# Second token tile's first residual moved from the Vector engine to an identity matmul and a Scalar copy, with a retimed order of the expert-down gathers

A Trainium2 kernel in raw Bass, reviewed for correctness before it was run.

## The reference

~~~python
import math
import jax
import jax.numpy as jnp
from jax import lax
import numpy as np
D_MODEL = 1024
BATCH = 1
SEQ = 256
DEPTH = 1
EPS = 1e-6
NEG_INF = -1e30
FORCE_BONUS = 1e4
NSA_HEADS = 8
NSA_KV_GROUPS = 2
NSA_HPG = NSA_HEADS // NSA_KV_GROUPS
NSA_HEAD_DIM = 64
CMP_BLOCK = 32
CMP_STRIDE = 16
CMP_HIDDEN = 128
SEL_BLOCK = 64
SEL_TOPK = 16
N_LOCAL_FORCED = 2
WINDOW = 512
SEL_Q_CHUNK = 64
Q_BLOCK = 128
MLA_HEADS = 8
MLA_Q_LORA = 256
MLA_KV_LORA = 128
MLA_NOPE_DIM = 64
MLA_ROPE_DIM = 32
MLA_V_DIM = 64
ROPE_THETA = 10000.0
PEER_HEADS = 8
PEER_N_KEYS = 128
PEER_N_EXPERTS = PEER_N_KEYS * PEER_N_KEYS
PEER_QUERY_DIM = 256
PEER_TOPK = 16
PEER_TOKEN_CHUNK = 256
NSA_Q_W = NSA_HEADS * NSA_HEAD_DIM
NSA_KV_W = NSA_KV_GROUPS * NSA_HEAD_DIM
NSA_GATE_W = 3 * NSA_HEADS
MLA_OUT_W = MLA_HEADS * MLA_V_DIM
IN_SPLITS = (NSA_Q_W, NSA_KV_W, NSA_KV_W, NSA_KV_W, NSA_KV_W, NSA_KV_W, NSA_KV_W, NSA_GATE_W,
             MLA_Q_LORA, MLA_KV_LORA, MLA_ROPE_DIM, D_MODEL, D_MODEL)
IN_WIDTH = sum(IN_SPLITS)
kernel_name = 'nsa_mla_peer_hybrid_block'
def rms_norm(x, g):
    xf = x.astype(jnp.float32)
    y = xf * lax.rsqrt(jnp.mean(xf * xf, axis=-1, keepdims=True) + EPS)
    return (y * g.astype(jnp.float32)).astype(x.dtype)
def masked_softmax(s, mask):
    s = jnp.where(mask, s.astype(jnp.float32), NEG_INF)
    m = jnp.max(s, axis=-1, keepdims=True)
    p = jnp.where(mask, jnp.exp(s - m), 0.0)
    return p / jnp.maximum(jnp.sum(p, axis=-1, keepdims=True), 1e-30)
def alibi_slopes(n):
    return 2.0 ** (-8.0 * jnp.arange(1, n + 1, dtype=jnp.float32) / n)
def rope_cos_sin(positions, dim):
    inv = ROPE_THETA ** (-jnp.arange(0, dim, 2, dtype=jnp.float32) / dim)
    ang = positions.astype(jnp.float32)[..., None] * inv
    return jnp.cos(ang), jnp.sin(ang)
def apply_rope(x, cos, sin):
    x1, x2 = jnp.split(x.astype(jnp.float32), 2, axis=-1)
    return jnp.concatenate([x1 * cos - x2 * sin, x1 * sin + x2 * cos], axis=-1)
def _to_chunks(a, axis, n):
    shp = a.shape
    a = a.reshape(shp[:axis] + (n, shp[axis] // n) + shp[axis + 1:])
    return jnp.moveaxis(a, axis, 0)
def _from_chunks(a, axis):
    a = jnp.moveaxis(a, 0, axis)
    shp = a.shape
    return a.reshape(shp[:axis] + (shp[axis] * shp[axis + 1],) + shp[axis + 2:])
def _split_columns(a, sizes):
    offsets = np.cumsum(np.array(sizes))[:-1].tolist()
    return jnp.split(a, offsets, axis=-1)
def nsa_compress(kv_heads, pos_emb, w1, w2):
    T = kv_heads.shape[2]
    nc = (T - CMP_BLOCK) // CMP_STRIDE + 1
    idx = jnp.arange(nc)[:, None] * CMP_STRIDE + jnp.arange(CMP_BLOCK)[None, :]
    blocks = kv_heads[:, :, idx, :] + pos_emb.astype(jnp.float32)
    flat = blocks.reshape(blocks.shape[:3] + (CMP_BLOCK * NSA_HEAD_DIM,))
    return jax.nn.gelu(flat @ w1.astype(jnp.float32)) @ w2.astype(jnp.float32)
def nsa_attention(q, k_cmp, v_cmp, k_sel, v_sel, k_win, v_win, gate_logits,
                  cmp_pos_k, cmp_w1_k, cmp_w2_k, cmp_pos_v, cmp_w1_v, cmp_w2_v):
    f32 = jnp.float32
    B, T, _ = q.shape
    G, HPG, dk = NSA_KV_GROUPS, NSA_HPG, NSA_HEAD_DIM
    slopes = alibi_slopes(NSA_HEADS).reshape(G, HPG)
    pos = jnp.arange(T)
    qh = q.astype(f32).reshape(B, T, G, HPG, dk).transpose(0, 2, 3, 1, 4) * (dk ** -0.5)
    def heads(a):
        return a.astype(f32).reshape(B, T, G, dk).transpose(0, 2, 1, 3)
    kc = nsa_compress(heads(k_cmp), cmp_pos_k, cmp_w1_k, cmp_w2_k)
    vc = nsa_compress(heads(v_cmp), cmp_pos_v, cmp_w1_v, cmp_w2_v)
    nc = kc.shape[2]
    cmp_start = jnp.arange(nc) * CMP_STRIDE
    dist_c = pos[:, None] - (cmp_start + CMP_BLOCK - 1)[None, :]
    s_c = jnp.einsum('bghtd,bgnd->bghtn', qh, kc) - slopes[None, :, :, None, None] * dist_c
    p_c = masked_softmax(s_c, dist_c >= 0)
    o_cmp = jnp.einsum('bghtn,bgnd->bghtd', p_c, vc)
    ns = T // SEL_BLOCK
    sel_start = jnp.arange(ns) * SEL_BLOCK
    overlap = jnp.clip(jnp.minimum(cmp_start[:, None] + CMP_BLOCK, sel_start[None, :] + SEL_BLOCK)
                       - jnp.maximum(cmp_start[:, None], sel_start[None, :]), 0, None).astype(f32) / CMP_BLOCK
    importance = jnp.einsum('bghtn,ns->bgts', p_c, overlap)
    back = (pos // SEL_BLOCK)[:, None] - jnp.arange(ns)[None, :]
    causal_blk = back >= 0
    forced = causal_blk & ((back < N_LOCAL_FORCED) | (jnp.arange(ns)[None, :] == 0))
    sel_score = jnp.where(causal_blk, importance + FORCE_BONUS * forced.astype(f32), NEG_INF)
    top_s, sel_idx = lax.top_k(sel_score, min(SEL_TOPK, ns))
    sel_ok = top_s > 0.5 * NEG_INF
    ks_blocks = heads(k_sel).reshape(B, G, ns, SEL_BLOCK, dk)
    vs_blocks = heads(v_sel).reshape(B, G, ns, SEL_BLOCK, dk)
    bi = jnp.arange(B)[:, None, None, None]
    gi = jnp.arange(G)[None, :, None, None]
    def sel_chunk(args):
        qc, idx, ok, tq = args
        c, k = idx.shape[2], idx.shape[3]
        kg = ks_blocks[bi, gi, idx]
        vg = vs_blocks[bi, gi, idx]
        s = jnp.einsum('bghqd,bgqkld->bghqkl', qc, kg)
        kpos = idx[..., None] * SEL_BLOCK + jnp.arange(SEL_BLOCK)
        dist = tq[None, None, :, None, None] - kpos
        mask = ok[..., None] & (dist >= 0)
        s = s - slopes[None, :, :, None, None, None] * dist[:, :, None]
        p = masked_softmax(s.reshape(B, G, HPG, c, k * SEL_BLOCK), mask.reshape(B, G, 1, c, k * SEL_BLOCK))
        return jnp.einsum('bghqm,bgqmd->bghqd', p, vg.reshape(B, G, c, k * SEL_BLOCK, dk))
    nq = T // SEL_Q_CHUNK
    o_sel = _from_chunks(lax.map(sel_chunk, (_to_chunks(qh, 3, nq), _to_chunks(sel_idx, 2, nq),
                                             _to_chunks(sel_ok, 2, nq), pos.reshape(nq, SEL_Q_CHUNK))), 3)
    nb = T // Q_BLOCK
    kw_all = heads(k_win)
    vw_all = heads(v_win)
    band = jnp.arange(nb)[:, None] * Q_BLOCK - WINDOW + jnp.arange(WINDOW + Q_BLOCK)[None, :]
    def win_chunk(args):
        qc, kpos, tq = args
        kidx = jnp.clip(kpos, 0, T - 1)
        kb = kw_all[:, :, kidx]
        vb = vw_all[:, :, kidx]
        s = jnp.einsum('bghqd,bgkd->bghqk', qc, kb)
        dist = tq[:, None] - kpos[None, :]
        mask = (kpos[None, :] >= 0) & (dist >= 0) & (dist < WINDOW)
        s = s - slopes[None, :, :, None, None] * dist
        return jnp.einsum('bghqk,bgkd->bghqd', masked_softmax(s, mask), vb)
    o_win = _from_chunks(lax.map(win_chunk, (_to_chunks(qh, 3, nb), band, pos.reshape(nb, Q_BLOCK))), 3)
    gates = jax.nn.sigmoid(gate_logits.astype(f32)).reshape(B, T, 3, G, HPG).transpose(2, 0, 3, 4, 1)[..., None]
    o = gates[0] * o_cmp + gates[1] * o_sel + gates[2] * o_win
    return o.transpose(0, 3, 1, 2, 4).reshape(B, T, NSA_Q_W).astype(q.dtype)
def mla_attention(c_q, c_kv, k_rope, positions, q_norm_g, kv_norm_g, w_uq, w_ukv):
    f32 = jnp.float32
    B, T, _ = c_q.shape
    H = MLA_HEADS
    q = (rms_norm(c_q, q_norm_g) @ w_uq).astype(f32).reshape(B, T, H, MLA_NOPE_DIM + MLA_ROPE_DIM)
    kv = (rms_norm(c_kv, kv_norm_g) @ w_ukv).astype(f32).reshape(B, T, H, MLA_NOPE_DIM + MLA_V_DIM)
    q_nope, q_pe = q[..., :MLA_NOPE_DIM], q[..., MLA_NOPE_DIM:]
    k_nope, v = kv[..., :MLA_NOPE_DIM], kv[..., MLA_NOPE_DIM:]
    cos, sin = rope_cos_sin(positions, MLA_ROPE_DIM)
    q_pe = apply_rope(q_pe, cos[:, :, None], sin[:, :, None])
    k_pe = apply_rope(k_rope, cos, sin)
    qf = jnp.concatenate([q_nope, q_pe], axis=-1) * ((MLA_NOPE_DIM + MLA_ROPE_DIM) ** -0.5)
    kf = jnp.concatenate([k_nope, jnp.broadcast_to(k_pe[:, :, None, :], (B, T, H, MLA_ROPE_DIM))], axis=-1)
    qh = qf.transpose(0, 2, 1, 3)
    kh = kf.transpose(0, 2, 1, 3)
    vh = v.transpose(0, 2, 1, 3)
    pos = jnp.arange(T)
    nb = T // Q_BLOCK
    def blk(args):
        qc, tq = args
        s = jnp.einsum('bhqd,bhkd->bhqk', qc, kh)
        p = masked_softmax(s, tq[:, None] >= pos[None, :])
        return jnp.einsum('bhqk,bhkd->bhqd', p, vh)
    o = _from_chunks(lax.map(blk, (_to_chunks(qh, 2, nb), pos.reshape(nb, Q_BLOCK))), 2)
    return o.transpose(0, 2, 1, 3).reshape(B, T, MLA_OUT_W).astype(c_q.dtype)
def peer_ffn(x, w_query, sub_keys_1, sub_keys_2, expert_down, expert_up):
    f32 = jnp.float32
    B, T, D = x.shape
    H, K = PEER_HEADS, PEER_TOPK
    q = (x @ w_query).astype(f32).reshape(B, T, H, 2, PEER_QUERY_DIM // 2)
    s1 = jnp.einsum('bthd,nd->bthn', q[..., 0, :], sub_keys_1.astype(f32))
    s2 = jnp.einsum('bthd,nd->bthn', q[..., 1, :], sub_keys_2.astype(f32))
    v1, i1 = lax.top_k(s1, K)
    v2, i2 = lax.top_k(s2, K)
    cand_s = (v1[..., :, None] + v2[..., None, :]).reshape(B, T, H, K * K)
    cand_e = (i1[..., :, None] * PEER_N_KEYS + i2[..., None, :]).reshape(B, T, H, K * K)
    top_s, top_pos = lax.top_k(cand_s, K)
    experts = jnp.take_along_axis(cand_e, top_pos, axis=-1)
    g = jax.nn.softmax(top_s, axis=-1)
    n_tok = B * T
    c = math.gcd(n_tok, PEER_TOKEN_CHUNK)
    n_chunk = n_tok // c
    def expert_chunk(args):
        xt, e, gt = args
        u = expert_down[e].astype(f32)
        hdn = jax.nn.gelu(jnp.einsum('chkd,cd->chk', u, xt.astype(f32)))
        return jnp.einsum('chk,chkd->cd', gt * hdn, expert_up[e].astype(f32))
    y = lax.map(expert_chunk, (x.reshape(n_chunk, c, D), experts.reshape(n_chunk, c, H, K),
                               g.reshape(n_chunk, c, H, K)))
    return y.reshape(B, T, D).astype(x.dtype)
def setup_inputs(seed: int = 0) -> dict:
    key = jax.random.key(seed)
    ks = jax.random.split(key, 24)
    f32 = jnp.float32
    def nrm(k, shape, scale):
        return jax.random.normal(k, shape, f32) * scale
    def gain(k, n):
        return 1.0 + 0.02 * jax.random.normal(k, (DEPTH, n), f32)
    dk = NSA_HEAD_DIM
    return {
        'x': jax.random.normal(ks[0], (BATCH, SEQ, D_MODEL), f32),
        'positions': jnp.broadcast_to(jnp.arange(SEQ, dtype=jnp.int32)[None, :], (BATCH, SEQ)),
        'norm1_g': gain(ks[1], D_MODEL),
        'w_in': nrm(ks[2], (DEPTH, D_MODEL, IN_WIDTH), D_MODEL ** -0.5),
        'nsa_cmp_pos_k': nrm(ks[3], (DEPTH, CMP_BLOCK, dk), 0.1),
        'nsa_cmp_w1_k': nrm(ks[4], (DEPTH, CMP_BLOCK * dk, CMP_HIDDEN), (CMP_BLOCK * dk) ** -0.5),
        'nsa_cmp_w2_k': nrm(ks[5], (DEPTH, CMP_HIDDEN, dk), CMP_HIDDEN ** -0.5),
        'nsa_cmp_pos_v': nrm(ks[6], (DEPTH, CMP_BLOCK, dk), 0.1),
        'nsa_cmp_w1_v': nrm(ks[7], (DEPTH, CMP_BLOCK * dk, CMP_HIDDEN), (CMP_BLOCK * dk) ** -0.5),
        'nsa_cmp_w2_v': nrm(ks[8], (DEPTH, CMP_HIDDEN, dk), CMP_HIDDEN ** -0.5),
        'mla_q_norm_g': gain(ks[9], MLA_Q_LORA),
        'mla_kv_norm_g': gain(ks[10], MLA_KV_LORA),
        'mla_w_uq': nrm(ks[11], (DEPTH, MLA_Q_LORA, MLA_HEADS * (MLA_NOPE_DIM + MLA_ROPE_DIM)), MLA_Q_LORA ** -0.5),
        'mla_w_ukv': nrm(ks[12], (DEPTH, MLA_KV_LORA, MLA_HEADS * (MLA_NOPE_DIM + MLA_V_DIM)), MLA_KV_LORA ** -0.5),
        'w_branch_nsa': nrm(ks[13], (DEPTH, NSA_Q_W, D_MODEL), NSA_Q_W ** -0.5),
        'w_branch_mla': nrm(ks[14], (DEPTH, MLA_OUT_W, D_MODEL), MLA_OUT_W ** -0.5),
        'w_out': nrm(ks[15], (DEPTH, D_MODEL, D_MODEL), D_MODEL ** -0.5),
        'norm2_g': gain(ks[16], D_MODEL),
        'peer_w_query': nrm(ks[17], (DEPTH, D_MODEL, PEER_HEADS * PEER_QUERY_DIM), D_MODEL ** -0.5),
        'peer_sub_keys_1': nrm(ks[18], (DEPTH, PEER_N_KEYS, PEER_QUERY_DIM // 2), (PEER_QUERY_DIM // 2) ** -0.5),
        'peer_sub_keys_2': nrm(ks[19], (DEPTH, PEER_N_KEYS, PEER_QUERY_DIM // 2), (PEER_QUERY_DIM // 2) ** -0.5),
        'peer_expert_down': nrm(ks[20], (DEPTH, PEER_N_EXPERTS, D_MODEL), D_MODEL ** -0.5),
        'peer_expert_up': nrm(ks[21], (DEPTH, PEER_N_EXPERTS, D_MODEL), PEER_HEADS ** -0.5),
        'norm_f_g': 1.0 + 0.02 * jax.random.normal(ks[22], (D_MODEL,), f32),
    }
def reference(x, positions, norm1_g, w_in, nsa_cmp_pos_k, nsa_cmp_w1_k, nsa_cmp_w2_k,
              nsa_cmp_pos_v, nsa_cmp_w1_v, nsa_cmp_w2_v, mla_q_norm_g, mla_kv_norm_g,
              mla_w_uq, mla_w_ukv, w_branch_nsa, w_branch_mla, w_out, norm2_g,
              peer_w_query, peer_sub_keys_1, peer_sub_keys_2, peer_expert_down,
              peer_expert_up, norm_f_g):
    h = x
    for layer in range(DEPTH):
        xn = rms_norm(h, norm1_g[layer])
        (nsa_q, k_cmp, v_cmp, k_sel, v_sel, k_win, v_win, nsa_gates,
         mla_cq, mla_ckv, mla_kr, gate_nsa, gate_mla) = _split_columns(xn @ w_in[layer], IN_SPLITS)
        o_nsa = nsa_attention(nsa_q, k_cmp, v_cmp, k_sel, v_sel, k_win, v_win, nsa_gates,
                              nsa_cmp_pos_k[layer], nsa_cmp_w1_k[layer], nsa_cmp_w2_k[layer],
                              nsa_cmp_pos_v[layer], nsa_cmp_w1_v[layer], nsa_cmp_w2_v[layer])
        o_mla = mla_attention(mla_cq, mla_ckv, mla_kr, positions, mla_q_norm_g[layer],
                              mla_kv_norm_g[layer], mla_w_uq[layer], mla_w_ukv[layer])
        y_nsa = o_nsa @ w_branch_nsa[layer]
        y_mla = o_mla @ w_branch_mla[layer]
        merged = jax.nn.sigmoid(gate_nsa) * y_nsa + jax.nn.sigmoid(gate_mla) * y_mla
        h = h + merged @ w_out[layer]
        h = h + peer_ffn(rms_norm(h, norm2_g[layer]), peer_w_query[layer], peer_sub_keys_1[layer],
                         peer_sub_keys_2[layer], peer_expert_down[layer], peer_expert_up[layer])
    return rms_norm(h, norm_f_g)
_drawn_inputs = setup_inputs
def setup_inputs(seed=0):
    import zlib
    import numpy as np
    out = dict(_drawn_inputs(seed))
    spreads = {}
    factors = {'norm1_g': 3.342,
     'nsa_cmp_pos_k': 7.703,
     'mla_q_norm_g': 7.362,
     'mla_kv_norm_g': 5.149,
     'norm_f_g': 7.974,
     'nsa_cmp_pos_v': 7.017,
     'norm2_g': 7.704}
    for name, (base, spread) in spreads.items():
        noise = np.random.default_rng([zlib.crc32(name.encode()), seed]).standard_normal(out[name].shape)
        drawn = base * np.exp(spread * noise) if base else spread * noise
        out[name] = jnp.asarray(drawn.astype(out[name].dtype))
    for name, factor in factors.items():
        out[name] = (out[name] * factor).astype(out[name].dtype)
    return out
~~~

## The kernel before

This version passed the check below.

Parts that the change does not touch are left out, as marked.

~~~python
from contextlib import ExitStack
import numpy as np
import concourse.bass as bass
from concourse import mybir
F32 = mybir.dt.float32
U32 = mybir.dt.uint32
I32 = mybir.dt.int32
ALU = mybir.AluOpType
ACT = mybir.ActivationFunctionType
AXX = mybir.AxisListType.X
P = 128
DM = 1024
TOK = 256
NT = TOK // P
KC = DM // P
HD = 64
NH = 8
NCMP = TOK // 16
ROPE = 32
QKW = HD + ROPE
NK = 128
TOP = 16
EPS = 1e-6
NEG = -1e30
LOWEST = -3e38
GELU_C = 0.044715
GELU_S = float(np.sqrt(2.0 / np.pi))
RING = 8
SLOTS = TOP
STEPS = 2 * NH
LAST = STEPS - 1
DIAGS = SLOTS
LAG = 5
ADDED = (1, 3, 5, 7, 9)
HALVED = (11, 12, 13, 14, 15)
WEIGHED = [k for k in range(SLOTS) if k not in ADDED + HALVED]
TAIL = STEPS * SLOTS - SLOTS - LAG
C_KCMP, C_VCMP, C_KSEL, C_VSEL, C_KWIN, C_VWIN, C_GATE, C_CQ, C_GN = (
    512, 640, 768, 896, 1024, 1152, 1280, 1304, 1720)
MLA_W = 416
CHUNKS = [(C_CQ, MLA_W), (C_KCMP, 512), (C_KWIN, 280), (0, 512)] + [(C_GN + 512 * c, 512) for c in range(4)]
CHUNK_UNITS = (2, 7, 10, 14)
# ... lines 43 to 65 left out
def block_program(nc, a, out):
    ctx = ExitStack()
    with ctx:
        def sb(name, words, dt=F32):
            return ctx.enter_context(nc.sbuf_tensor(name, [P, words], dt))
        def sem(name):
            return ctx.enter_context(nc.semaphore(name))
# ... lines 73 to 87 left out
        banks = [ctx.enter_context(nc.psum_tensor(f"bank{i}", [P, 512], F32)) for i in range(4)]
        xn_ps = ctx.enter_context(nc.psum_tensor("xn_ps", [P, DM], F32))
        banks += [xn_ps[:, 0:512], xn_ps[:, 512:DM]]
        banks += [ctx.enter_context(nc.psum_tensor(f"bank{i}", [P, 512], F32)) for i in (6, 7)]
# ... lines 92 to 168 left out
        VBD = in_b(512)
# ... lines 170 to 258 left out
        GROUPS = [("sel", 0), ("win", 0), ("sel", 1), ("win", 1), ("mla", 0), ("mla", 1)]
        UNITS = [(kind, t, j) for kind, t in GROUPS for j in range(4)]
# ... lines 261 to 272 left out
        HALVES = (slice(0, HD), slice(HD, P))
        PARTS = 7
        FACTORS = 4
        GATE_MM = 4 * PARTS * FACTORS
        GATE_FOLD, GATE_HID, GATE_CMP, GATE_PRE = 8, 22, 40, 44
# ... lines 278 to 293 left out
        def xt2_bank(t, half):
            return ((4, 5), (2, 3))[t][half]
        def wo_bank(t, half):
            return 2 + half
        def y_bank(t, n):
# ... lines 299 to 328 left out
        def _(sp):
# ... lines 330 to 352 left out
            for t in range(2):
                sp.dma_start(xs[:, t, :], a["x"][tok_rows[t], :]).then_inc(x_in[t], 16)
            load_chunk(0)
            load_chunk(1)
# ... lines 357 to 385 left out
            out_rows = a["w_out"].rearrange("(k p) n -> p k n", p=P)
            sp.dma_start(wo[:, 0:6, :], out_rows[:, 0:6, :]).then_inc(wo_in, 16)
            sp.wait_ge(s_mm, len(UNITS))
            sp.dma_start(wo[:, 6:8, :], out_rows[:, 6:8, :]).then_inc(wo_late_in, 16)
            sp.wait_ge(g_mm, 4 * PARTS)
            for t in range(2):
                sp.dma_start(xs[:, t, :], a["x"][tok_rows[t], :]).then_inc(x_back[t], 16)
            sp.wait_ge(ot_cp, 4)
            query_columns = a["w_query"].rearrange("(k p) n -> p k n", p=P)
            sp.dma_start(wq[:, :, 0:512], query_columns[:, :, 0:512]).then_inc(wq01_in, 16)
            sp.dma_start(wq[:, :, 512:2048], query_columns[:, :, 512:2048]).then_inc(wq_in, 16)
            sp.wait_ge(wo_mm, 4)
            sp.dma_start(gf_nat, a["norm_f_g"].rearrange("(k p) -> k p", p=P)).then_inc(gf_in, 16)
            sp.wait_ge(out_ready, 1)
            for n in (STEPS * SLOTS - 2, STEPS * SLOTS - 1):
                sp.wait_ge(*up_landed(n))
            sp.dma_start(out[tok_rows[0], :], xs[:, 0, :]).then_inc(out_sem, 16)
            for half in range(2):
                sp.wait_ge((out_ready, out_act)[half], (2, 1)[half])
                sp.dma_start(out[tok_rows[1], cols[half]], out1(half)).then_inc(out_sem, 16)
            sp.wait_ge(out_sem, 48)
        @block.gpsimd
        def _(pool):
# ... lines 409 to 437 left out
            for h in range(NH - 1, -1, -1):
# ... lines 439 to 443 left out
                if h == 3:
                    for t in range(2):
                        for part, width in enumerate((256, 128)):
                            pool.wait_ge(ssq_mla, 2 * t + part + 1)
                            rstd(stat[:, 8 + 2 * t + part:9 + 2 * t + part], stat[:, 4 + 2 * t + part:5 + 2 * t + part], width).then_inc(rstd_mla, 1)
            pool.memset(qm, 0.0)
            pool.memset(km, 0.0).then_inc(clear, 1)
# ... lines 451 to 508 left out
            def down(n):
# ... lines 510 to 512 left out
                elif n == 1:
                    pool.wait_ge(chosen_ready, 1)
                elif 0 < s < 2 and k % 8 == 0 or n == 8:
                    pool.wait_ge(chosen_ready, n // 8 + 1)
                elif k == 0:
                    pool.wait_ge(chosen_ready, s + 3)
                if n >= RING:
                    pool.wait_ge(dn_used, n - RING + 1)
                gather(ring_dn[k % RING], dn_in[k % RING], a["expert_down"], k, s)
            def up(n):
                s, k = n // SLOTS, n % SLOTS
                low, slot, turn = up_place(n)
                if n >= TAIL + 2 * RING:
                    pool.wait_ge(up_used, n - 2 * RING + 1)
                elif low:
                    pool.wait_ge(dn_used, (STEPS - 1) * SLOTS + RING + slot + 1)
                elif n >= TAIL:
                    pool.wait_ge(up_used, TAIL - RING + (n - TAIL) // 2 + 1)
                elif n >= RING:
                    pool.wait_ge(up_used, n - RING + 1)
                gather(up_row(n), up_landed(n)[0], a["expert_up"], k, s)
            for n in range(13):
                if n == RING // 2:
                    pool.wait_ge(y_mm, 6)
                down(n)
            pool.wait_ge(y_mm, 8)
            for n in range(4):
                up(n)
                down(13 + n)
            down(17)
            pool.wait_ge(wo_half, 1)
            for n in range(4, RING):
                up(n)
                down(14 + n)
            for n in range(22, 24):
                down(n)
            done = 16 + RING
            for n in range(RING, STEPS * SLOTS):
                if n == 4 * SLOTS:
                    rstd_h(1)
                if n == LAST * SLOTS:
                    pool.wait_ge(ssq3, 1)
                    rstd(stat[:, 26:27], stat[:, 24:25], DM).then_inc(rstd3, 1)
                up(n)
                for _ in range(2):
                    if done <= n + SLOTS + LAG and done < STEPS * SLOTS:
                        down(done)
                        done += 1
        @block.scalar
        def _(act):
            own = Steps(act, own_act)
            def copy(out_, in_, scale=1.0):
                return act.activation(out_, in_, ACT.Copy, scale=scale)
            for n, name in enumerate(("norm1_g", "norm2_g")):
                act.dma_start(g_nat[n * KC:(n + 1) * KC, :], a[name].rearrange("o (k p) -> (o k) p", p=P)).then_inc(gain_in, 16)
            for t in range(2):
                act.wait_ge(x_in[t], 16)
                act.activation(gt[:, t, DM + 512:2 * DM], xs[:, t, 512:DM], ACT.Square, scale=float(DM ** -0.5),
                               accum_out=stat[:, 12 + t:13 + t]).then_inc(ssq[t], 1)
            act.dma_start(gmc[:, 0:2], a["mla_q_norm_g"].rearrange("o (k p) -> p (o k)", p=P), allow_slow_non_contiguous=True).then_inc(vec_in, 16)
            act.dma_start(gmc[:, 2:3], a["mla_kv_norm_g"].rearrange("o (k p) -> p (o k)", p=P), allow_slow_non_contiguous=True).then_inc(vec_in, 16)
            act.dma_start(pos_i32[:, :], a["positions"].rearrange("o (t p) -> p (o t)", p=P), allow_slow_non_contiguous=True).then_inc(pos_in, 16)
            for n, name in enumerate(("sub_keys_1", "sub_keys_2")):
                act.dma_start(sk_in[:, n * P:(n + 1) * P], a[name]).then_inc(sk_sem, 16)
            for v, name in enumerate(("pos_k", "pos_v")):
                act.dma_start(pos_nat[:, v, :], a[name].rearrange("(l h) d -> l (h d)", h=2)).then_inc(posv_in, 16)
            def a_unit(u, dst, cols=None, scale=1.0):
                act.wait_ge(a_mm, u + 1)
                w = cols or dst.shape[-1]
                return copy(dst, banks[6 + u % 2][:, 0:w], scale)
            for t in range(2):
                act.wait_ge(rstd1, t + 1)
# ... lines 585 to 602 left out
            act.wait_ge(sk_mm, 1)
            copy(skT[:, :], banks[3][:, 0:256])
            copy(pos_row, banks[3][:, 256:288].rearrange("p (v l) -> p v l", v=2)).then_inc(sk_cp, 1)
            mla_scale = float(np.float32(QKW ** -0.5))
            def by_rows(dst, b, n, scale=1.0):
                pairs = banks[b][:, :].rearrange("p (a b) -> p a b", a=2)
                for e, rows in enumerate(HALVES):
                    last = copy(dst[rows, 2 * n:2 * n + 2, e, :], pairs[rows], scale)
                last.then_inc(j_act, 1)
            act.wait_ge(clear, 1)
# ... lines 613 to 628 left out
            def gate_copy(c):
                act.wait_ge(g_mm, PARTS * c + 1)
                copy(gate_part(c, 1, 1), product(PARTS * c)).then_inc(g_act, 1)
            def gate_tanh(c):
                for t in (1, 0):
# ... lines 634 to 641 left out
            copy(kcT[0:HD, 0:16], banks[2][0:HD, 0:16])
            copy(kcT[HD:P, 16:32], banks[2][HD:P, 16:32]).then_inc(kc_cp, 1)
            for t in range(2):
                act.wait_ge(sc_max, t + 1)
# ... lines 646 to 648 left out
            def turned_copy(n):
# ... lines 650 to 652 left out
                if turned_after(n) > 0:
                    act.wait_ge(pv_mm, turned_after(n))
                copy(to[:, place * w:(place + 1) * w], banks[2 + n % 2][:, 0:w]).then_inc(pt_cp, 1)
            def outputT_copy(b):
                t, part = b % 2, b // 2
                act.wait_ge(pv_mm, (2, 4, 5, 6)[b])
                copy(oTv[:, 4 * part:4 * part + 4, tok_rows[t]], out_bank(t)[:, :].rearrange("p (a b) -> p a b", a=4)).then_inc(ot_cp, 1)
            N = len(UNITS)
            read, rest = PARTS + 1, 1
            for n, (kind, t, j) in enumerate(UNITS):
                if n >= 2:
                    act.wait_ge(pt_mm, n - 1)
                K = (t + 1) * P
# ... lines 666 to 679 left out
                    turned_copy(n - 2)
                if n in (11, 19, 23):
                    outputT_copy({11: 0, 19: 1, 23: 2}[n])
            assert read > 3 * PARTS and rest == 3
            for n in (N - 2, N - 1):
                turned_copy(n)
            outputT_copy(3)
            gate_tanh(3)
            def mergedT_copy(t):
                for half in range(2):
                    act.wait_ge(mg_mm, 2 * t + half + 1)
                    copy(xTv[:, 4 * half:4 * half + 4, tok_rows[t]],
                         banks[mg_bank(t, half)][:, :].rearrange("p (a b) -> p a b", a=4), 0.5).then_inc(mg_cp, 1)
            def square_h(t):
                for half in range(2):
                    act.wait_ge(h_ready, 2 * t + half + 1)
                    at_sum = 32 + 2 * t + half
                    act.activation(mla_gate(t, half), xs[:, t, cols[half]], ACT.Square, accum_out=stat[:, at_sum:at_sum + 1]).then_inc(ssq2, 1)
            def scaledT_copy(t):
                act.wait_ge(gain_held, 1)
                for half in range(2):
                    act.wait_ge(xt2_mm, 2 * t + half + 1)
                    for k in range(4):
                        last = copy(oTv[:, 4 * half + k, tok_rows[t]], banks[xt2_bank(t, half)][:, k * P:(k + 1) * P],
                                    g2c[:, 4 * half + k:4 * half + k + 1])
                    last.then_inc(xt2_cp, 1)
            def back_copy():
                for half in range(2):
                    act.wait_ge(back_mm, half + 1)
                    own.mark(copy(xn1[:, cols[half]], banks[xt2_bank(1, half)][:, :]))
            def fill_xn1():
                own.wait()
                act.wait_ge(dn_used, NH * SLOTS)
                for half in range(2):
                    copy(xn_ps[:, cols[half]], xn1[:, cols[half]]).then_inc(xn_in, 1)
            def first_query_copy():
                act.wait_ge(q_mm, 1)
                copy(q_T[:, 0:P], first_qT[0]).then_inc(qt_cp, 1)
            def query_copy(p):
                act.wait_ge(q_mm, p + 2)
                copy(q_tok, banks[6][:, 0:256]).then_inc(q_cp, 1)
            def queryT_copy(p):
                act.wait_ge(qt_mm, p)
                copy(q_T, banks[6][:, 256:512]).then_inc(qt_cp, 1)
            def softmax_exp(p):
                act.wait_ge(top_ready, p + 1)
# ... lines 726 to 736 left out
            mergedT_copy(0)
            square_h(0)
            first_query_copy()
            softmax_exp(0)
            query_copy(1)
            queryT_copy(1)
            mergedT_copy(1)
            softmax_exp(1)
            query_copy(2)
            queryT_copy(2)
            gelu_tanh(0)
            for s in range(LAST):
                for k in range(SLOTS):
                    if s == NH - 4 and k == SLOTS - 1:
                        scaledT_copy(1)
                        back_copy()
                    diagonal(k, s)
                if s == 0:
                    query_copy(3)
                    queryT_copy(3)
                    square_h(1)
                if s == 1:
                    for half in range(2):
                        act.wait_ge(gain_mm, 2 + half)
                        copy(gfb[:, cols[half]], banks[2 + half][:, :]).then_inc(gain_held, 1)
                if s + 2 < STEPS:
                    softmax_exp(s + 2)
                if s + 4 < STEPS:
                    query_copy(s + 4)
                    queryT_copy(s + 4)
                if s == LAST - 2:
                    act.wait_ge(hy_ready, 1)
                    act.activation(gt[:, 1, 0:DM], xs[:, 0, :], ACT.Square, accum_out=stat[:, 24:25]).then_inc(ssq3, 1)
                gelu_tanh(s + 1)
                if s + 1 == NH - 1:
                    fill_xn1()
            for k in WEIGHED:
# ... lines 774 to 777 left out
            act.wait_ge(half_used, 1)
            act.activation(gt[:, 1, cols[0]], banks[expert_bank(LAST, 0)][:, :], ACT.Square, scale=float(DM ** -0.5),
                           accum_out=stat[:, 28:29]).then_inc(ssq3, 1)
            act.wait_ge(ssq3, 3)
            act.activation(stat[:, 27:28], stat[:, 28:29], ACT.Sqrt, bias=stat[:, 29:30]).then_inc(rstd3, 1)
            act.wait_ge(hg_ready, 1)
            act.wait_ge(rstd3, 3)
            copy(out1(1), out1(1), stat[:, 27:28]).then_inc(out_act, 1)
        @block.vector
        def _(dve):
# ... lines 788 to 794 left out
            def normedT(t, half):
                if half == 0:
                    dve.wait_ge(rt_mm, t + 1)
                    dve.wait_ge(xr_cp, 2 * t + 2)
                dve.tensor_tensor(out=xTv[:, 4 * half:4 * half + 4, tok_rows[t]], in0=raw[t][:, 4 * half:4 * half + 4, :],
                                  in1=bc(banks[4 + t][:, 0:1], [[0, 4], [1, P]]), op=ALU.mult).then_inc(xt_cp, 1)
            def square_x(t):
                dve.wait_ge(x_in[t], 16)
                dve.tensor_tensor_reduce(out=gt[:, t, DM:DM + 512], in0=xs[:, t, 0:512], in1=xs[:, t, 0:512], scale=1.0 / DM, scalar=0.0,
                                         op0=ALU.mult, op1=ALU.add, accum_out=stat[:, t:t + 1]).then_inc(ssq[t], 1)
            dve.memset(skT[:, P:2 * P], 1.0).then_inc(ones_ready, 1)
# ... lines 806 to 957 left out
            def weighed(n):
                kind, t, j = UNITS[n]
                K = (t + 1) * P
# ... lines 961 to 964 left out
                for e, h in enumerate((first, second)):
                    part = P_sb[n % 2][:, e, 0:K]
                    gate = 24 * t + (8 if kind == "sel" else 16) + h
                    if kind == "mla":
                        last = dve.tensor_scalar(out=part, in0=part, scalar1=coef[:, by + e:by + e + 1], scalar2=None, op0=ALU.mult)
                    else:
                        last = dve.tensor_scalar(out=part, in0=part, scalar1=coef[:, by + e:by + e + 1],
                                                 scalar2=nsag[:, gate:gate + 1], op0=ALU.mult, op1=ALU.mult)
                last.then_inc(p_weighed, 1)
            N = len(UNITS)
            read = PARTS + 2
            for n in range(N + 3):
# ... lines 977 to 979 left out
                if n < N:
                    kind, t, j = UNITS[n]
                    K = (t + 1) * P
                    dve.wait_ge(s_mm, n + 1)
                    for e, h in enumerate(heads(kind, j)):
                        bias = maskM[:, t * P:t * P + K] if kind == "mla" else biasN[:, h, t * P:t * P + K]
                        m = 2 * (n % 2) + e
                        dve.tensor_tensor_reduce(out=S_sb[n % 2][:, e, 0:K], in0=banks[e][:, 0:K], in1=bias,
                                                 scale=-1.0, scalar=-LOWEST, op0=ALU.add, op1=ALU.min, accum_out=mxs[:, m:m + 1]).then_inc(s_max, 1)
                if 1 <= n <= N:
                    weighed(n - 1)
            assert read == 4 * PARTS
            dve.wait_ge(gate_ready, 8)
            def gated(t, n):
                dve.wait_ge(y_mm, 4 * t + n + 1)
                part = gt[:, t, n * 512:(n + 1) * 512]
                dve.scalar_tensor_tensor(out=part, in0=part, scalar=1.0, in1=banks[y_bank(t, n)][:, :], op0=ALU.add,
                                         op1=ALU.mult).then_inc(y_used, 1)
            def merge(t, half):
                dve.wait_ge(y_used, 4 * t + half + 3)
                part = gt[:, t, cols[half]]
                dve.tensor_tensor(out=part, in0=part, in1=mla_gate(t, half), op=ALU.add).then_inc(merged, 1)
            def residual(t, half):
                if half == 0:
                    dve.wait_ge(x_back[t], 16)
                dve.wait_ge(wo_mm, 2 * t + half + 1)
                part = xs[:, t, cols[half]]
                dve.tensor_tensor(out=part, in0=part, in1=banks[wo_bank(t, half)][:, :], op=ALU.add).then_inc(h_ready, 1)
            def scaledT_copy(half):
                dve.wait_ge(xt2_mm, half + 1)
                dve.tensor_tensor(out=oTv[:, 4 * half:4 * half + 4, tok_rows[0]],
                                  in0=banks[xt2_bank(0, half)][:, :].rearrange("p (a b) -> p a b", a=4),
                                  in1=bc(g2c[:, 4 * half:4 * half + 1], [[1, 4], [0, P]]), op=ALU.mult).then_inc(xt2_cp, 1)
            for n in range(3):
                gated(0, n)
            merge(0, 0)
            gated(0, 3)
            merge(0, 1)
            for half in range(2):
                residual(0, half)
                scaledT_copy(half)
            def top16(*searches):
                for values, index, src, scratch in searches:
                    own.mark(dve.max(values[:, 0:8], src))
                own.wait()
                yield
                for values, index, src, scratch in searches:
                    own.mark(dve.match_replace(scratch, values[:, 0:8], src, LOWEST))
                for values, index, src, scratch in searches:
                    own.mark(dve.max_index(index[:, 0:8], values[:, 0:8], src))
                own.wait()
                yield
                for values, index, src, scratch in searches:
                    own.mark(dve.max(values[:, 8:16], scratch))
                own.wait()
                yield
                for values, index, src, scratch in searches:
                    own.mark(dve.max_index(index[:, 8:16], values[:, 8:16], scratch))
# ... lines 1038 to 1164 left out
            AHEAD = 7
            OWN_TURN = 27
# ... lines 1167 to 1171 left out
            def dot(k, s):
                dve.wait_ge(dn_in[k % RING], (2 * s + k // RING + 1) * 16)
                row = ring_dn[k % RING]
                dve.tensor_tensor_reduce(out=row, in0=xn_ps[:, :], in1=row, scale=1.0, scalar=0.0,
                                         op0=ALU.mult, op1=ALU.add, accum_out=hdn[:, k:k + 1]).then_inc(dn_used, 1)
# ... lines 1177 to 1185 left out
            def add_y(t, half):
                part = xs[:, t, cols[half]]
                return dve.tensor_tensor(out=part, in0=part, in1=banks[2 * t + half][:, :], op=ALU.add)
            def add_row(k, at=slice(0, DM)):
                arrived, count = up_landed(LAST * SLOTS + k)
                dve.wait_ge(arrived, count)
                return dve.scalar_tensor_tensor(out=xs[:, 1, at], in0=up_row(LAST * SLOTS + k, at), scalar=of_slot(cof, LAST, k),
                                                in1=xs[:, 1, at], op0=ALU.mult, op1=ALU.add)
            def norm_f(t, at=slice(0, DM)):
                dve.scalar_tensor_tensor(out=xs[:, t, at], in0=xs[:, t, at], scalar=stat[:, 26 + t:27 + t], in1=gfb[:, at],
                                         op0=ALU.mult, op1=ALU.mult).then_inc(out_ready, 1)
            dve.wait_ge(q_mm, 2)
            dve.tensor_copy(q_T[:, P:2 * P], first_qT[1]).then_inc(qd_cp, 1)
            for _ in choose_by_eight(0):
                pass
            for n in range(2):
                gated(1, n)
            picking = None
            dve.wait_ge(xn_in, 2)
            for s in range(2):
                for k in range(SLOTS):
                    dot(k, s)
                    if s == 1 and k == 0:
                        coefficients(0)
                        softmax(1, 0)
                        for half in range(2):
                            residual(1, half)
                        picking = choose(2, 0)
                        next(picking)
                    if s == 0 and k in (3, 5):
                        half = (k - 3) // 2
                        gated(1, 2 + half)
                    if s == 0 and k == 5:
                        softmax(0, 0)
                        picking = choose_by_eight(1)
                    if s == 1 and k == SLOTS - AHEAD:
                        picking = choose(3, 0)
                        next(picking)
                    if picking is not None:
                        next(picking, None)
                        if k < SLOTS - AHEAD or s == 0:
                            next(picking, None)
                        if s == 0 and k < 9:
                            next(picking, None)
                    if s == 0 and k == SLOTS - 1:
                        for _ in picking:
                            pass
# ... lines 1233 to 1282 left out
            dve.tensor_tensor_reduce(out=gt[:, 1, cols[1]], in0=xs[:, 1, cols[1]], in1=xs[:, 1, cols[1]], scale=1.0 / DM, scalar=EPS,
                                     op0=ALU.mult, op1=ALU.add, accum_out=stat[:, 29:30]).then_inc(ssq3, 1)
            dve.tensor_tensor(out=out1(1), in0=xs[:, 1, cols[1]], in1=gfb[:, cols[1]], op=ALU.mult).then_inc(hg_ready, 1)
            dve.wait_ge(ssq3, 3)
            dve.wait_ge(rstd3, 2)
# ... lines 1288 to 1292 left out
        def _(pe):
            idn = ident[:, :]
            ones = skT[:, P:2 * P]
            def mm(out_, lhsT, rhs, start=True, stop=True):
                return pe.matmul(out_, lhsT, rhs, start=start, stop=stop)
            def tr(out_, in_):
# ... lines 1299 to 1339 left out
            def gate_step(upto):
                while gate_done[0] < upto:
                    q, k = gate_done[0] // FACTORS, gate_done[0] % FACTORS
                    c, i = q // PARTS, q % PARTS
                    if k == 0:
# ... lines 1345 to 1354 left out
                        else:
                            pe.wait_ge(g_dve, 6 * c + (i - 2 if i > 1 else i - 1))
                    left = (x_part(0, 0), x_part(0, 1), xsum2, x_part(1, 0), xsum1, x_part(1, 1), xsum4)[i]
                    right = (w_part(c, 0, 0), w_part(c, 1, 0), wsum2, w_part(c, 0, 1), wsum1, w_part(c, 1, 0), w_part(c, 1, 1))[i]
# ... lines 1359 to 1413 left out
            for t, b in enumerate((3, 0)):
                if t == 1:
                    pe.wait_ge(j_act, 1)
                else:
                    pe.wait_ge(sk_cp, 1)
                mm(banks[b][:, :], mlaT[:, 2, tok_rows[t]], w_ukv[:, :, HD:2 * HD]).then_inc(j_mm, 1)
            pe.wait_ge(win_q_in, 16 * 2 * KC)
            for j in range(4):
                transposed(chunk(3), lambda w, j=j: w[:, j * P:(j + 1) * P])
            for t, b in enumerate((1, 4)):
                pe.wait_ge(roped, 2 if t else 1)
                if t == 0:
                    pe.wait_ge(j_act, 2)
# ... lines 1427 to 1470 left out
            def scores(n):
                kind, t, j = UNITS[n]
                K = (t + 1) * P
# ... lines 1474 to 1496 left out
            def values(group):
# ... lines 1498 to 1502 left out
                for j in range(0, 4, many):
# ... lines 1504 to 1506 left out
                    for c in range(t + 1):
                        for e, h in enumerate(heads(kind, j)):
                            if kind == "mla":
                                v = vml[:, c, h * HD:(h + 1) * HD]
                            else:
                                v = val[0 if kind == "sel" else 1][:, c, e * HD:(e + 1) * HD]
                            last = mm(out_bank(t)[HALVES[e], j * P:(j + many) * P], v, parts[:, :, e, c, :],
                                      kind == "mla" and j == 0 and c == 0, kind != "sel" and j + many == 4 and c == t)
                last.then_inc(pv_mm, 1)
            def branch_part(t, n, ks):
                part, half = n // 2, n % 2
                for k in ks:
                    last = mm(banks[y_bank(t, n)][:, :], oTv[:, 4 * part + k, tok_rows[t]],
                              (wbn, wbm)[part][:, k, half * 512:(half + 1) * 512], k == 0, k == 3)
                if 3 in ks:
                    last.then_inc(y_mm, 1)
            def branch(t, n):
                pe.wait_ge(ot_cp, 2 * (n // 2) + t + 1)
                branch_part(t, n, range(4))
            N = len(UNITS)
# ... lines 1527 to 1529 left out
            for n in range(N + 3):
                work = []
                if 2 <= n < N + 2:
                    work.append(lambda: turn(n - 2))
                if n >= 6 and n % 4 == 2:
                    work.append(lambda: values((n - 6) // 4))
                work.append(lambda: gate_step(gate_upto(n)))
# ... lines 1537 to 1544 left out
                if n == N + 1:
                    branch(0, 1)
            def mergedT(t, half):
                if t == 0:
                    pe.wait_ge(merged, half + 1)
                else:
                    pe.wait_ge(y_used, 7 + half)
                for k in range(4):
                    to, at_ = banks[mg_bank(t, half)][:, k * P:(k + 1) * P], (4 * half + k) * P
                    if t == 0:
                        last = tr(to, gt[:, 0, at_:at_ + P])
                    else:
                        mm(to, gt[:, 1, at_:at_ + P], idn, True, False)
                        last = mm(to, gt[:, 1, DM + at_:DM + at_ + P], idn, False, True)
                last.then_inc(mg_mm, 1)
            def w_out_part(t, half, ks):
                pe.wait_ge(mg_cp, 2 * t + max(ks) // 4 + 1)
                for k in ks:
                    last = mm(banks[wo_bank(t, half)][:, :], xTv[:, k, tok_rows[t]], wo[:, k, half * 512:(half + 1) * 512], k == 0, k == KC - 1)
                if KC - 1 in ks:
                    last.then_inc(wo_mm, 1)
                elif t == 1 and half == 1:
                    last.then_inc(wo_half, 1)
            def hiddenT(t, half):
                pe.wait_ge(h_ready, 2 * t + half + 1)
                for k in range(4):
                    last = tr(banks[xt2_bank(t, half)][:, k * P:(k + 1) * P], xs[:, t, (4 * half + k) * P:(4 * half + k + 1) * P])
                last.then_inc(xt2_mm, 1)
            def back(t, signal):
                pe.wait_ge(xt2_cp, 2 * t + 2)
                for half in range(2):
                    for k in range(4):
                        last = tr(banks[xt2_bank(t, half)][:, k * P:(k + 1) * P], oTv[:, 4 * half + k, tok_rows[t]])
                    last.then_inc(signal, 1)
            def first_query(d, half):
                pe.wait_ge(xt2_cp, half + 1)
                for k in range(4 * half, 4 * half + 4):
                    last = mm(first_qT[d], wq[:, k, d * P:(d + 1) * P], oTv[:, k, tok_rows[0]], k == 0, k == KC - 1)
                if half == 1:
                    last.then_inc(q_mm, 1)
            def query(p):
                t, head = tile_of(p), p % NH
                if p == 1:
                    pe.wait_ge(qt_cp, 1)
                else:
                    pe.wait_ge(q_cp, p - 1)
                for k in range(KC):
                    last = mm(banks[6][:, 0:256], oTv[:, k, tok_rows[t]], wq[:, k, head * 256:(head + 1) * 256], k == 0, k == KC - 1)
                last.then_inc(q_mm, 1)
            def queryT(p):
# ... lines 1595 to 1599 left out
            def key_scores(p):
# ... lines 1601 to 1605 left out
                last.then_inc(key_mm, 1)
            def weigh(k, s, start=False, stop=(), nth=None):
                pe.wait_ge(diag_ready, s * SLOTS + (k if nth is None else nth) + 1)
                n = s * SLOTS + k
                arrived, count = up_landed(n)
                pe.wait_ge(arrived, count)
                for half in range(2):
                    last = mm(banks[expert_bank(s, half)][:, :], diag[:, k, :], up_row(n, cols[half]), start, half in stop)
                last.then_inc(up_used, 1)
            def weigh_half(k, nth, stop):
# ... lines 1616 to 1618 left out
                pe.wait_ge(arrived, count)
                return mm(banks[expert_bank(LAST, 0)][:, :], diag[:, k, :], up_row(n, cols[0]), False, stop)
            pe.wait_ge(wbm_in, 16)
            pe.wait_ge(g_dve, 24)
# ... lines 1623 to 1642 left out
            first_query(1, 1)
            pe.wait_ge(qd_cp, 1)
            key_scores(0)
            back(0, xn_in)
            branch(1, 0)
            branch(1, 1)
            query(1)
            branch(1, 2)
            queryT(1)
            branch(1, 3)
            key_scores(1)
            for half in range(2):
                mergedT(1, half)
            for ks in (range(4), range(4, 8)):
                for half in range(2):
                    w_out_part(1, half, ks)
            pe.wait_ge(wq_in, 16)
            query(2)
            queryT(2)
            key_scores(2)
            def weigh_turn(t, k, s):
                pe.wait_ge(diag_ready, s * SLOTS + k + 1)
                pe.wait_ge(up_in[k % RING], (2 * s + k // RING + 1) * 16)
                for half in range(2):
                    last = mm(banks[2 * t + half][:, :], diag[:, k, :], ring_up[:, k % RING, cols[half]], False, False)
                last.then_inc(up_used, 1)
            def query_turn(t, head, p):
                pe.wait_ge(xt2_cp, 2 * t + 2)
                pe.wait_ge(q_cp, p - 1)
                for k in range(KC):
                    last = mm(banks[6][:, 0:256], oTv[:, k, tok_rows[t]], wq[:, k, bass.ds(head * 256, 256)], k == 0, k == KC - 1)
                last.then_inc(q_mm, 1)
            def step_turn(t, s, ask=None, ahead=0):
                for n in range(SLOTS):
                    k = (n + ahead) % SLOTS
                    at_step = s - 1 if n + ahead < 0 else s + 1 if n + ahead >= SLOTS else s
                    weigh_turn(t, k, at_step)
                    if ask is not None:
# ... lines 1681 to 1700 left out
            pe.wait_ge(gf_in, 16)
            pe.wait_ge(h_ready, 4)
            for half in range(2):
                for k in range(4):
# ... lines 1705 to 1729 left out
_NAMES = {"w_in": "w_in", "norm1_g": "norm1_g", "pos_k": "nsa_cmp_pos_k", "w1k": "nsa_cmp_w1_k", "w2k": "nsa_cmp_w2_k",
# ... lines 1731 to 1735 left out
def kernel(**inputs):
# ... lines 1737 to 1740 left out
    for short, name in _NAMES.items():
# ... lines 1742 to 1745 left out
        args[short] = nc.dram_tensor(f"in_{short}", v.shape, mybir.dt.from_np(v.dtype), kind="ExternalInput").ap()
    out = nc.dram_tensor("out", (TOK, DM), F32, kind="ExternalOutput").ap()
# ... lines 1748 to 1751 left out
~~~

## The change

The change takes the second token tile's residual addition off the busy Vector engine. TensorE adds the tokens into the open `w_out` accumulation with an identity matmul, and ScalarE copies the finished sum from PSUM into `xs[:, 1, :]` and raises `h_ready`. The Pool queue also issues one more down-row gather before `up(8)`. It then runs slightly less far ahead during the first step, so that up rows are not held behind down rows.

~~~diff
--- before.py
+++ after.py
@@ -543,20 +543,20 @@
             pool.wait_ge(wo_half, 1)
             for n in range(4, RING):
                 up(n)
                 down(14 + n)
-            for n in range(22, 24):
+            for n in range(22, 25):
                 down(n)
-            done = 16 + RING
+            done = 17 + RING
             for n in range(RING, STEPS * SLOTS):
                 if n == 4 * SLOTS:
                     rstd_h(1)
                 if n == LAST * SLOTS:
                     pool.wait_ge(ssq3, 1)
                     rstd(stat[:, 26:27], stat[:, 24:25], DM).then_inc(rstd3, 1)
                 up(n)
                 for _ in range(2):
-                    if done <= n + SLOTS + LAG and done < STEPS * SLOTS:
+                    if done <= n + SLOTS + (LAG if n >= SLOTS else LAG - 2) and done < STEPS * SLOTS:
                         down(done)
                         done += 1
         @block.scalar
         def _(act):
@@ -694,8 +694,12 @@
                 for half in range(2):
                     act.wait_ge(h_ready, 2 * t + half + 1)
                     at_sum = 32 + 2 * t + half
                     act.activation(mla_gate(t, half), xs[:, t, cols[half]], ACT.Square, accum_out=stat[:, at_sum:at_sum + 1]).then_inc(ssq2, 1)
+            def hidden_copy():
+                for half in range(2):
+                    act.wait_ge(wo_mm, 3 + half)
+                    copy(xs[:, 1, cols[half]], banks[wo_bank(1, half)][:, :]).then_inc(h_ready, 1)
             def scaledT_copy(t):
                 act.wait_ge(gain_held, 1)
                 for half in range(2):
                     act.wait_ge(xt2_mm, 2 * t + half + 1)
@@ -751,8 +755,9 @@
                         scaledT_copy(1)
                         back_copy()
                     diagonal(k, s)
                 if s == 0:
+                    hidden_copy()
                     query_copy(3)
                     queryT_copy(3)
                     square_h(1)
                 if s == 1:
@@ -998,14 +1003,14 @@
             def merge(t, half):
                 dve.wait_ge(y_used, 4 * t + half + 3)
                 part = gt[:, t, cols[half]]
                 dve.tensor_tensor(out=part, in0=part, in1=mla_gate(t, half), op=ALU.add).then_inc(merged, 1)
-            def residual(t, half):
+            def residual(half):
                 if half == 0:
-                    dve.wait_ge(x_back[t], 16)
-                dve.wait_ge(wo_mm, 2 * t + half + 1)
-                part = xs[:, t, cols[half]]
-                dve.tensor_tensor(out=part, in0=part, in1=banks[wo_bank(t, half)][:, :], op=ALU.add).then_inc(h_ready, 1)
+                    dve.wait_ge(x_back[0], 16)
+                dve.wait_ge(wo_mm, half + 1)
+                part = xs[:, 0, cols[half]]
+                dve.tensor_tensor(out=part, in0=part, in1=banks[wo_bank(0, half)][:, :], op=ALU.add).then_inc(h_ready, 1)
             def scaledT_copy(half):
                 dve.wait_ge(xt2_mm, half + 1)
                 dve.tensor_tensor(out=oTv[:, 4 * half:4 * half + 4, tok_rows[0]],
                                   in0=banks[xt2_bank(0, half)][:, :].rearrange("p (a b) -> p a b", a=4),
@@ -1015,9 +1020,9 @@
             merge(0, 0)
             gated(0, 3)
             merge(0, 1)
             for half in range(2):
-                residual(0, half)
+                residual(half)
                 scaledT_copy(half)
             def top16(*searches):
                 for values, index, src, scratch in searches:
                     own.mark(dve.max(values[:, 0:8], src))
@@ -1207,10 +1212,8 @@
                     dot(k, s)
                     if s == 1 and k == 0:
                         coefficients(0)
                         softmax(1, 0)
-                        for half in range(2):
-                            residual(1, half)
                         picking = choose(2, 0)
                         next(picking)
                     if s == 0 and k in (3, 5):
                         half = (k - 3) // 2
@@ -1559,13 +1562,16 @@
                 last.then_inc(mg_mm, 1)
             def w_out_part(t, half, ks):
                 pe.wait_ge(mg_cp, 2 * t + max(ks) // 4 + 1)
                 for k in ks:
-                    last = mm(banks[wo_bank(t, half)][:, :], xTv[:, k, tok_rows[t]], wo[:, k, half * 512:(half + 1) * 512], k == 0, k == KC - 1)
-                if KC - 1 in ks:
+                    last = mm(banks[wo_bank(t, half)][:, :], xTv[:, k, tok_rows[t]], wo[:, k, half * 512:(half + 1) * 512], k == 0, t == 0 and k == KC - 1)
+                if t == 0 and KC - 1 in ks:
                     last.then_inc(wo_mm, 1)
                 elif t == 1 and half == 1:
                     last.then_inc(wo_half, 1)
+            def add_tokens(half):
+                pe.wait_ge(x_back[1], 16)
+                mm(banks[wo_bank(1, half)][:, :], idn, xs[:, 1, cols[half]], False, True).then_inc(wo_mm, 1)
             def hiddenT(t, half):
                 pe.wait_ge(h_ready, 2 * t + half + 1)
                 for k in range(4):
                     last = tr(banks[xt2_bank(t, half)][:, k * P:(k + 1) * P], xs[:, t, (4 * half + k) * P:(4 * half + k + 1) * P])
@@ -1657,9 +1663,11 @@
                 for half in range(2):
                     w_out_part(1, half, ks)
             pe.wait_ge(wq_in, 16)
             query(2)
+            add_tokens(0)
             queryT(2)
+            add_tokens(1)
             key_scores(2)
             def weigh_turn(t, k, s):
                 pe.wait_ge(diag_ready, s * SLOTS + k + 1)
                 pe.wait_ge(up_in[k % RING], (2 * s + k // RING + 1) * 16)
~~~

## The check

The check is the build for the chip, then a run in the instruction-level simulator with its race detector on. The run must end, and the outputs must be finite and agree with the reference within bounds. The ways it can end:

A. it passes
B. a data race: two accesses to the same memory (SBUF, PSUM or DRAM) that nothing orders, a PSUM bank conflict among them
C. a semaphore race: a wait that different increments can meet, or an increment or clear that is not ordered with a wait and can change what the wait sees
D. deadlock or hang: instructions wait on each other for ever, whether the build finds the cycle, the simulator stops, or the run times out
E. NaN or inf turns up in an output or on the way
F. wrong values: finite, but they differ from the reference by more than the check allows
G. a read of memory that was never written or still holds another tile's data, or an access out of bounds
H. the build refuses the kernel: no space, an operand or instruction that the hardware rules do not allow, or a check of the builder such as low-precision accumulation
I. the chip stops the program with an error

## The review, before the run

**Accumulation in banks 2 and 3.** `w_out_part(1, half, ks)` opens each bank at `k == 0`. It no longer closes, because the stop argument is `t == 0 and k == KC - 1`. `add_tokens(half)` continues with start False and stop True. Between the two, PE issues `query(2)` and `queryT(2)`, both in bank 6, so no start flag touches banks 2 or 3. The Trainium skill's PSUM page says a start clears written bits only in its own bank, so the sum survives. `idn.T @ xs` is `xs`, with 512 fp32 columns in one bank.

**`wo_mm` counts.** Tile 0 gives 1 and 2, and `add_tokens` gives 3 and 4. `hidden_copy` waits for `3 + half`, `residual(half)` for `half + 1`, and SP for 4 before `gf_nat`. All are reachable. SP issues both `wq` loads before its wait on 4, so PE's `wq_in` wait closes no cycle.

**`wo_half` counts.** The `elif t == 1 and half == 1` branch now fires for both `ks` ranges, so the semaphore ends at 2. Pool waits for 1. PE increments in order, so the first increment still means `wo[:, 0:4]` has been read. The extra one is harmless.

**`xs[:, 1, :]`.** The `x_back[1]` DMA writes it and PE reads it after `pe.wait_ge(x_back[1], 16)`. ScalarE overwrites each half only after that half's `wo_mm`, which covers both the DMA write and the PE read. `square_h(1)` waits for `h_ready` 3 and 4, so the same-engine read after write has a semaphore. The Vector engine next touches this tile in `add_y(1, ...)` and `add_row`, long after it waits on later Scalar results such as the second filling of `xn_ps`.

**`h_ready` with two writers.** Vector gives 1 and 2, Scalar gives 3 and 4. PE's `hiddenT(0, half)` waits for Vector's pair before the later matmuls that release Scalar. Scalar's `square_h(0)` also waits for 2. A wait for 3 or 4 therefore cannot be met early.

**Banks 2 and 3 reused.** PE waits for `h_ready` 4 before the final-gain matmuls and `hiddenT(1, ...)` waits for it too. That count now marks the end of the Scalar reads, so reader and writer stay apart.

**Vector engine's lost wait.** `residual(1, half)` had also told Vector that PE was past `w_out`. The next work is `choose(2, 0)`, which needs `key_scores(2)`, issued after `add_tokens(1)`. The ordering returns at once.

**Scalar order.** `hidden_copy` follows the sixteen step-0 diagonals. There are `DIAGS = SLOTS` places, so these should need no earlier weighing. It precedes `query_copy(3)`, so a PE wait on `h_ready` 4 anywhere after `key_scores(2)` can be met. `add_tokens` needs query copies 1 and 2 and `mergedT_copy(1)`, which Scalar has already made.

**Pool order.** `down(24)` waits for `chosen_ready` 4 and `dn_used` 17, that is `dot(0, 1)`. `choose_by_eight(1)` is drained before that dot. `up(8)` already needed `weigh(0, 0)`, whose coefficients come after the same dot, so nothing new can block. The loop then issues 25 and 26 after `up(8)`, 27 and 28 after `up(9)`, one each to 34 after `up(15)`, 35 and 36 after `up(16)`, 37 and 38 after `up(17)`, then the old schedule. No row is skipped or repeated.

Going ahead sooner, 26 and 28 wait for dots 18 and 20, which need `key_scores(2)` but no later weighing. Going ahead later, `up(12)` to `up(17)` have downs 30, 31, 32, 33, 34 and 36 before them. They need `weigh(4)` to `weigh(9)` of step 0. Those need coefficients from dot 16 and, through interleaved queries, at most the start of `choose(3, 0)` at dot 25. The margin is adequate.

**Numerics.** The addition stays in fp32, and only the rounding order changes. A flipped expert choice is possible but improbable.

**Least trust.** The interleaving of PE step 0 with `key_scores(3)` and the `h_ready` wait lies partly in omitted lines. A cycle there is the main residual risk.

Chances: A 90%, B 3%, C 1%, D 3%, E 0.5%, F 1%, G 0.5%, H 0.5%, I 0.5%.

Forecast: A

## The result

The version passed the check. It also gave the right result on a Trainium2 chip.

## Which parts matter

Each of these was run through the same check:

- the change without its part at lines 1568 to 1662 (from `def hiddenT(t, half):`) of the kernel before: deadlocked ("DeadlockException: Deadlock detected! / simulate(): machine quiescent with 19 timeline(s) still parked — deadlock: /   core 0 I-129: parked on SemWait { wait: SyncWait { sync_type: semaphore, id: 203, ant_name: Some("wo_mm"), wait_mode: sem_ge_imm, wait_value: Some(4), wait_reg: None }, receive_overhead_ns: 0 }")

## Why

**The recorded runs.** The full change passed and gave the right result on a chip. Run without its last part, whose span holds the two `add_tokens` calls beside `query(2)` and `queryT(2)`, it deadlocked; of the 19 parked timelines, the one printed waits for `wo_mm` to reach 4.

**Why that deadlock follows.** In the new code `w_out_part` raises `wo_mm` only under `if t == 0 and KC - 1 in ks`. Tile 0 therefore gives 1 and 2, and nothing but `add_tokens` gives 3 and 4.

In SP's code order, `sp.wait_ge(wo_mm, 4)` comes after both `wq` loads. In PE's code order, the missing increments stood after `pe.wait_ge(wq_in, 16)`. With the calls gone, PE has no later increment to offer, so SP waits for an event that no engine will issue.

ScalarE's `act.wait_ge(wo_mm, 3 + half)` would stop at 3 before it could reach 4. Among the printed waits, the quoted one is therefore SP's.

**No cycle with the calls in place.** The third and fourth `wo_mm` now come after `wq_in`. SP issues the load that raises `wq_in` before it waits on `wo_mm`. A `wo_mm` wait of 4 placed above that load would make SP and PE wait for each other (not run).

**The open sum in banks 2 and 3.** The group opens at `k == 0`. Its stop argument, `t == 0 and k == KC - 1`, is false for tile 1, and `add_tokens` ends it with `False, True`. The matmuls printed between write `banks[6]`, as `queryT_copy` shows for `queryT`. The Trainium skill's PSUM page says a start clears written bits only in its own bank and quadrants. On the chip, a start flag of True in `add_tokens` would replace the `w_out` sum with the tokens alone (not run).

**`xs[:, 1, :]`.** Its reload, PE's read of the tokens and ScalarE's overwrite form a chain:
- The DMA raises `x_back[1]`, and PE waits for 16 before reading the tokens.
- That read is the matmul carrying `.then_inc(wo_mm, 1)`.
- ScalarE overwrites the half only after that count.

Attaching `wo_mm` to the last `w_out` matmul, as before, would let ScalarE copy the sum and overwrite the tokens before PE has added them (not run).

**`h_ready` with two writers.** VectorE raises 1 and 2; ScalarE raises 3 and 4. `square_h(0)` waits for counts 1 and 2 earlier in ScalarE's own code, so its later increments cannot stand in for VectorE's. `square_h(1)` waits for 3 and 4, which orders ScalarE's read after its own write.

**Reuse of banks 2 and 3.** PE's `pe.wait_ge(h_ready, 4)`, before the final-gain matmuls, now marks the end of ScalarE's reads. `hiddenT(1, half)` also waits on `h_ready`.

**Pool order.** The fixed loop now ends at row 24 and `done` starts at 25. Rows 25 and 26 follow `up(8)`, 27 and 28 follow `up(9)`, and then one row follows each `up` through row 34 after `up(15)`. Rows 35 and 36 follow `up(16)`, and 37 and 38 follow `up(17)`, where the old schedule also stood at 38. Changing the range without `done` would have gathered row 24 twice and raised its landing semaphore too far (not run).

**What is not settled.** The gather order, `hidden_copy` and the removal of `residual(1, half)` were not left out one by one. The interleaving of PE's step 0 with later queries lies partly in omitted lines. For those places the pass of the whole is the evidence.

## On a chip

This version gave the right result on a Trainium2 chip, but nothing shown says how many runs or inputs that covers. By the Trainium skill's PSUM page, two engines in one bank and quadrant at once raise an error on the chip, so banks 2 and 3 rest on the `wo_mm` and `h_ready` waits in the code holding under real timing.

## The review in hindsight

The review forecast a pass, and it passed. The deciding step was the `wo_mm` count: "Tile 0 gives 1 and 2, and `add_tokens` gives 3 and 4", set against every printed wait on that semaphore. The run without the calls agrees, since the wait printed for its deadlock is on that semaphore at value 4.

The review also saw that PE's new increments stand behind `wq_in`, and placed SP's `wq` loads before SP's wait, which rules out a cycle between those two waits. Its list of gather rows agrees with a count by hand, including the return to the old schedule at row 38. It noticed the doubled `wo_half` increment and gave the reason it does no harm.

The printed lines show no real flaw in the reasoning. The place it trusted least, PE's step-0 interleaving against the `h_ready` wait, held in the run.

## What to carry to other kernels

When the final increment of an accumulation moves from one instruction to a later one, recount that semaphore over every waiter on every engine. Here the version without the later matmuls left the SP engine, which issues DMAs, waiting for ever. Then list what the new producer itself waits for, and check that none of those things can be issued only after one of the waiters has passed its wait, directly or through another engine. Check also that no matmul issued in between starts a group in the same bank, because the Trainium skill's PSUM page says a start clears the written bits of the whole bank in the quadrants it writes.
